# A change to a kernel

A Trainium2 kernel in raw Bass. Each change is traced through the code before it is run; then its result is given, and at the end why.

## The inputs

From the reference program:

~~~python
D_MODEL = 1024
BATCH = 1
SEQ = 256
DEPTH = 1
DEC_BATCH = 1
DEC_SEQ = 1024
PAST_LEN = 128
ATTN_HEADS = 8
ATTN_KV_HEADS = 2
HEAD_DIM = 64
ATTN_Q_WIDTH = ATTN_HEADS * HEAD_DIM
ATTN_KV_WIDTH = ATTN_KV_HEADS * HEAD_DIM
WINDOW = 128
ATTN_BLOCK = 128
NUM_BUCKETS = 32
MAX_DISTANCE = 128
GMLP_WIDTH = 512
GMLP_GROUPS = 4
GMLP_CHUNK = 128
SSD_INNER = 1024
SSD_HEAD_DIM = 64
SSD_HEADS = SSD_INNER // SSD_HEAD_DIM
SSD_GROUPS = 2
SSD_STATE = 128
SSD_CONV = 3
SSD_CHUNK = 128
SSD_XBC = SSD_INNER + 2 * SSD_GROUPS * SSD_STATE
N_DIR = 2
N_BRANCH = 3
FF_DIM = 4 * D_MODEL
EPS = 1e-6
NEG_INF = -1e30
IN_WIDTHS = (ATTN_Q_WIDTH, ATTN_KV_WIDTH, ATTN_KV_WIDTH, GMLP_WIDTH, GMLP_WIDTH,
             SSD_INNER, SSD_XBC, N_DIR * SSD_HEADS, N_BRANCH * D_MODEL)
IN_PROJ = sum(IN_WIDTHS)
kernel_name = 'hybrid_bidir_encoder'
~~~

The reference program's inputs, by name, type and shape:

~~~text
x_prompt: float32 [1, 256, 1024]
x_sample: float32 [1, 1024, 1024]
rel_bias: float32 [32, 8]
norm_mix_g: float32 [1, 1024]
w_in: float32 [1, 1024, 7456]
q_norm_g: float32 [1, 64]
k_norm_g: float32 [1, 64]
attn_sink: float32 [1, 8]
gmlp_ln_g: float32 [1, 512]
gmlp_ln_b: float32 [1, 512]
w_spatial: float32 [1, 4, 128, 128]
b_spatial: float32 [1, 4, 128]
conv_w: float32 [1, 3, 1536]
conv_b: float32 [1, 1536]
dt_bias: float32 [1, 2, 16]
a_log: float32 [1, 2, 16]
d_skip: float32 [1, 16]
ssd_norm_g: float32 [1, 1024]
w_up_attn: float32 [1, 512, 1024]
w_up_gmlp: float32 [1, 512, 1024]
w_up_ssd: float32 [1, 1024, 1024]
w_out: float32 [1, 1024, 1024]
norm_ff_g: float32 [1, 1024]
w_ff1: float32 [1, 1024, 4096]
w_ff2: float32 [1, 4096, 1024]
~~~

## The kernel

This version passes the check below. Parts that the changes do not touch are left out, as marked.

~~~python
from contextlib import ExitStack, contextmanager
import numpy as np
import concourse.bass as bass
from concourse import mybir
ALU = mybir.AluOpType
ACT = mybir.ActivationFunctionType
AX = mybir.AxisListType
F32 = mybir.dt.float32
F32R = mybir.dt.float32r
P = 128
D = 1024
SEQ_P, SEQ_S = 256, 1024
T = SEQ_P + SEQ_S
# ... lines 14 to 20 left out
FF = 4 * D
TPAD = T + 2 * P
_, C_K, _, _, _, C_Z, C_XBC, C_DT, C_GATE = np.cumsum(
    [0, 512, 128, 128, 512, 512, 1024, 1536, 32]).tolist()
IN_PROJ = C_GATE + 3 * D
N_QKV, N_UV, N_XBC, N_Z, N_GATE = 6, 8, 12, 8, 24
# ... lines 27 to 39 left out
GROUPS = ((0, 512), (512, 512), (1024, 256))
NG = len(GROUPS)
# ... lines 42 to 73 left out
def stage_semaphores(nc):
    used = []
    def sem(name):
        used.append(nc.alloc_semaphore(name=name))
        return used[-1]
# ... lines 79 to 85 left out
        ws = WeightStream(ctx, nc, lasting, a["w_tiles"])
# ... lines 87 to 103 left out
def three_products(pe, out, w_hi, w_lo, x_hi, x_lo, first, last):
    pe.matmul(out, w_hi, x_hi, start=first, stop=False)
    pe.matmul(out, w_lo, x_hi, start=False, stop=False)
    return pe.matmul(out, w_hi, x_lo, start=False, stop=last)
class WeightStream:
# ... lines 109 to 111 left out
        self.raw, self.hi, self.lo = sb("raw"), sb("hi", F32R), sb("lo", F32R)
# ... lines 113 to 115 left out
    def load(self, sp, s, n):
        if not (isinstance(n, int) and n < 2):
            sp.wait_ge(self.split_done, n - 1)
        src = self.tiles[n] if isinstance(n, int) else self.tiles[bass.ds(n, 1)].rearrange("o p c -> p (o c)")
        sp.dma_start(self.raw[:, s].rearrange("p k f -> p (k f)"), src).then_inc(self.raw_in[s], 16)
    def high_half(self, act, s, n):
        act.wait_ge(self.raw_in[s], n * 8 + (16 - 8 * s))
        act.activation(self.hi[:, s], self.raw[:, s], ACT.Identity).then_inc(self.hi_done, 1)
    def low_half(self, dve, s, n):
        dve.wait_ge(self.hi_done, n + 1)
        dve.tensor_tensor(self.lo[:, s], self.raw[:, s], self.hi[:, s].bitcast(F32),
                          ALU.subtract).then_inc(self.split_done, 1)
class Root:
# ... lines 129 to 134 left out
    def squares(self, act, g, ks=range(KD)):
        t0, n = GROUPS[g]
        for k in ks:
# ... lines 138 to 141 left out
            act.activation(to, self.x[:, k, t0:t0 + n], ACT.Square).then_inc(self.squared, 1)
    def add(self, dve, g, ks=range(1, KD)):
        t0, n = GROUPS[g]
# ... lines 145 to 152 left out
        t0, n = GROUPS[g]
# ... lines 154 to 165 left out
def project(nc, a, scratch, consts, ws, xn, bias, root, late, sem):
    xn_hi, xn_lo = xn
    masks, norm_g = consts["masks"], consts["norm_g"]
    with ExitStack() as ctx:
# ... lines 170 to 185 left out
        rows, grown = squares[0:32], (x_T[0:32, 7], x_T[0:32, 6])
# ... lines 187 to 190 left out
        acc = ctx.enter_context(nc.psum_tensor("acc", [P, 3, 512], F32))
        aux = ctx.enter_context(nc.psum_tensor("aux", [P, 1536], F32))
# ... lines 193 to 210 left out
        curved = sem("uv_curved")
# ... lines 212 to 236 left out
        with nc.Block() as block:
            @block.sync
            def _(sp):
                sp.dma_start(norm_g[:], a["norm_g"]).then_inc(gain_in, 16)
                ws.load(sp, 0, 0)
                for i, (g, lo, hi) in enumerate(PIECES):
                    t0, n = GROUPS[g]
                    sp.dma_start(x_T[:, lo:hi, t0:t0 + n], a["x_T"][:, lo:hi, t0:t0 + n]).then_inc(x_in[i], 16)
# ... lines 245 to 268 left out
                def store_rows(d):
                    sp.wait_ge(rows_read, d + 1)
                    sp.dma_start(scratch["ac"][:, d].rearrange("c h t -> h c t"),
                                 rows[16 * d:16 * d + 16, d].rearrange("h (c t) -> h c t", c=NT)).then_inc(rows_stored, 16)
# ... lines 273 to 275 left out
                for f in range(F_UV, F_XBC):
                    if f > F_UV:
                        ws.load(sp, f % 2, f + 4)
                    sp.wait_ge(curved, f - F_UV + 1)
# ... lines 280 to 305 left out
                for at, (lo, hi) in enumerate(((0, END[1][1]), END[2])):
                    sp.wait_ge(xbc_ready, N_XBC + 1 + at)
                    sp.dma_start(xbc_T[N_XBC - 1, :, lo:hi], x_T[:, 1, lo:hi]).then_inc(stored[1], 16)
# ... lines 309 to 405 left out
            def _(act):
# ... lines 407 to 421 left out
                def round_qk(f):
# ... lines 423 to 425 left out
                    act.activation(qk_hi[:], x_T[:, qk_slot[f % 3]], ACT.Identity).then_inc(qk_high, 1)
                def square(f):
                    act.wait_ge(evacuated, 3 * f + 3)
                    if f >= 2:
                        act.wait_ge(qk_ready, f - 1)
                    act.activation(squares[:, f % 2], x_T[:, qk_slot[f % 3]], ACT.Square).then_inc(squared, 1)
# ... lines 432 to 442 left out
                for g, (t0, n) in enumerate(GROUPS):
                    act.wait_ge(dt_full, g + 1)
                    act.activation(dt_T[:, t0:t0 + n], aux[:, t0:t0 + n], ACT.Identity).then_inc(dt_copied, 1)
# ... lines 446 to 456 left out
                def copy_rows(d):
# ... lines 458 to 464 left out
                    act.activation(rows[:, d], aux[0:32, 0:T], ACT.Identity).then_inc(rows_read, 1)
                for f in range(F_UV, F_XBC):
# ... lines 467 to 469 left out
                    act.activation(x_T[:, f % 2], x_T[:, f % 2], ACT.Gelu_apprx_tanh).then_inc(curved, 1)
# ... lines 471 to 477 left out
                    if f == 12:
                        act.wait_ge(sums_full, 1)
                        for d in range(2):
# ... lines 481 to 483 left out
                            act.activation(scan[:, :, S_SUM, 16 * d:16 * d + 16],
                                           sums_of[:, d, 1].rearrange("p (c h) -> p c h", c=NT), ACT.Identity).then_inc(sums_exp, 1)
# ... lines 486 to 497 left out
                for i, (lo, hi) in enumerate(END):
                    act.wait_ge(end_done, i + 1)
                    act.activation(x_T[:, 1, lo:hi], x_T[:, 1, lo:hi], ACT.Silu).then_inc(xbc_ready, 1)
            @block.vector
            def _(dve):
                def lower_x(g, ks=range(KD)):
                    t0, n = GROUPS[g]
                    for k in ks:
                        dve.wait_ge(x_high, g * KD + k + 1)
                        dve.scalar_tensor_tensor(xn_lo[:, k, t0:t0 + n], x_T[:, k, t0:t0 + n], norm_g[:, 0, k:k + 1],
                                                 xn_hi[:, k, t0:t0 + n].bitcast(F32), ALU.mult, ALU.subtract).then_inc(x_low, 1)
                def evacuate(out, tile, g):
                    t0, n = GROUPS[g]
                    src = aux[:, t0:t0 + n] if isinstance(tile, int) and tile == 1 else acc[:, g, 0:n]
                    dve.wait_ge(acc_full, tile * 3 + (g + 1))
                    dve.tensor_tensor(out[:, t0:t0 + n], src, root[:, t0:t0 + n], ALU.mult).then_inc(evacuated, 1)
                def normalise(f):
# ... lines 515 to 521 left out
                    dve.tensor_tensor(qk_lo[:], slot, qk_hi[:].bitcast(F32), ALU.subtract).then_inc(qk_low, 1)
# ... lines 523 to 561 left out
                def dt_end():
# ... lines 563 to 566 left out
                    dve.scalar_tensor_tensor(dt_e[:], dt_u[:], -1.0, dt_e[:], ALU.add, ALU.subtract).then_inc(dt_chain, 1)
# ... lines 568 to 572 left out
                    dve.tensor_tensor(scan[:, :, S_DT], dt_in[:], dt_e[:], ALU.subtract).then_inc(dt_chain, 1)
# ... lines 574 to 622 left out
                def conv(s, j, split):
                    raw, out = conv_raw[:, s], x_T[:, s]
                    dve.wait_ge(conv_done, j * 2 + 2)
                    for g in range(NG):
                        evacuate(raw, j + F_XBC, g)
# ... lines 628 to 634 left out
                    dve.tensor_scalar(out, raw, taps[:, s, 1:2], taps[:, s, 3:4], ALU.mult, ALU.add).then_inc(conv_step, 1)
                    dve.wait_ge(conv_step, j * 3 + 1)
                    for lo, hi in parts:
                        dve.scalar_tensor_tensor(out[:, lo + 1:hi], raw[:, lo:hi - 1], taps[:, s, 0:1], out[:, lo + 1:hi],
                                                 ALU.mult, ALU.add).then_inc(conv_step, 1)
                    dve.wait_ge(conv_step, j * 3 + 3)
                    for lo, hi in parts:
                        dve.scalar_tensor_tensor(out[:, lo:hi - 1], raw[:, lo + 1:hi], taps[:, s, 2:3], out[:, lo:hi - 1],
                                                 ALU.mult, ALU.add).then_inc(conv_done, 1)
                def last_conv():
                    s, j = 1, N_XBC - 1
                    raw, out = conv_raw[:, s], x_T[:, s]
# ... lines 647 to 650 left out
                    for i, (a0, b0) in enumerate(END):
                        evacuate(raw, j + F_XBC, i)
                        dve.wait_ge(evacuated, j * 3 + (3 * F_XBC + i + 1))
                        dve.tensor_scalar(out[:, a0:b0], raw[:, a0:b0], taps[:, s, 1:2], taps[:, s, 3:4], ALU.mult, ALU.add).then_inc(end_step, 1)
                        dve.wait_ge(end_step, 2 * i + 1)
                        pieces = [(max(a0, lo), min(b0, hi), lo, hi) for lo, hi in parts if max(a0, lo) < min(b0, hi)]
                        for a1, b1, lo, hi in pieces:
                            first = max(a1, lo + 1)
                            left = dve.scalar_tensor_tensor(out[:, first:b1], raw[:, first - 1:b1 - 1], taps[:, s, 0:1], out[:, first:b1],
# ... lines 660 to 662 left out
                        for a1, b1, lo, hi in pieces:
                            last = min(b1, hi - 1)
                            right = dve.scalar_tensor_tensor(out[:, a1:last], raw[:, a1 + 1:last + 1], taps[:, s, 2:3], out[:, a1:last],
# ... lines 666 to 675 left out
class LateTiles:
    def __init__(self, ctx, nc, sem, ws, scratch, xn):
        self.ws, self.xn, self.first = ws, xn, 0
        self.acc = ctx.enter_context(nc.psum_tensor("late_acc", [P, 2, 512], F32))
        self.out = scratch["late_T"]
        self.stored = [sem(f"late_stored{s}") for s in range(2)]
        self.full, self.read, self.curved = (sem(f"late_{w}") for w in ("full", "read", "curved"))
    def load(self, sp, s, m):
        self.ws.load(sp, s, m + (B_LATE + self.first))
    def store(self, sp, s, m, curved=False):
        if curved:
            sp.wait_ge(self.curved, m + 1)
        else:
            sp.wait_ge(self.read, m * 3 + 3)
        at = m + self.first
        dst = self.out[at] if isinstance(at, int) else self.out[bass.ds(at, 1)].rearrange("o p t -> p (o t)")
        sp.dma_start(dst, self.result[:, s]).then_inc(self.stored[s], 16)
# ... lines 693 to 701 left out
    def product(self, pe, s, m, g, ks=range(KD)):
        t0, n = GROUPS[g]
# ... lines 704 to 708 left out
        for k in ks:
            mm = three_products(pe, self.acc[:, (s + g) % 2, 0:n], self.ws.hi[:, s, k], self.ws.lo[:, s, k],
# ... lines 711 to 713 left out
    def read_out(self, act, s, m, g):
        t0, n = GROUPS[g]
# ... lines 716 to 718 left out
        act.activation(self.result[:, s, t0:t0 + n], self.acc[:, (s + g) % 2, 0:n], ACT.Identity).then_inc(self.read, 1)
    def read_out_with(self, dve, s, m, g, root):
        t0, n = GROUPS[g]
# ... lines 722 to 726 left out
    def silu(self, act, s, m):
        act.wait_ge(self.read, m * 3 + 3)
        act.activation(self.result[:, s], self.result[:, s], ACT.Silu).then_inc(self.curved, 1)
class RelativeBias:
# ... lines 731 to 758 left out
    def store_rows(self, sp):
        sp.wait_ge(self.filled, 1)
        for lo in (0, P + T):
            for kind in range(2):
                sp.dma_start(self.scratch["k_halves"][kind, :, lo:lo + P], self.zeros[:]).then_inc(self.pads_out, 16)
            sp.dma_start(self.scratch["v_tok"][lo:lo + P, :], self.zeros[:]).then_inc(self.pads_out, 16)
# ... lines 765 to 778 left out
def attention_and_gmlp(nc, a, scratch, consts, bias, x_root, late, sem):
# ... lines 780 to 782 left out
    with ExitStack() as ctx:
# ... lines 784 to 815 left out
        (small_in, shifted, shift_ok, turned, summed, mean, sq, var, ginv, root, vn, mixed, scaled, gated) = (
            sem("g_" + n) for n in ("small_in", "shifted", "shift_ok", "turned", "summed", "mean", "sq", "var", "inv",
                                    "root", "vn", "mixed", "scaled", "gated"))
# ... lines 819 to 821 left out
        with nc.Block() as block:
            @block.sync
            def _(sp):
# ... lines 825 to 835 left out
                for dst, src in ((w_sT[:], a["w_spatial_T"]), (ln_g[:], a["ln_g"]),
                                 (b_s[:].rearrange("p g t -> p (g t)"), a["b_spatial"].rearrange("o g t -> o (g t)").to_broadcast([P, E])),
                                 (ln_b[:], a["gmlp_ln_b"].to_broadcast([P, E]))):
                    sp.dma_start(dst, src).then_inc(small_in, 16)
# ... lines 840 to 842 left out
                for m in range(2):
                    late.load(sp, m, m + 2)
                    late.store(sp, m, m, True)
                def step(s, chunk, loads, gated_tile):
# ... lines 847 to 850 left out
                    late.store(sp, s, chunk + 2, gated_tile)
# ... lines 852 to 864 left out
            def _(pool):
                def load_qk(s, chunk):
# ... lines 867 to 872 left out
                    for i, to in enumerate((k_hi[0:HD], k_hi[HD:P], k_lo[0:HD], k_lo[HD:P])):
# ... lines 874 to 882 left out
            def _(pe):
                def scores(s, chunk, loads, between=lambda h: None):
                    pe.wait_ge(qk_in[s], loads)
                    for i, h in enumerate(ORDER):
# ... lines 887 to 934 left out
                def mix(s, chunk):
                    pe.wait_ge(vn, chunk + 1)
                    for g in range(G):
                        mm = pe.matmul(ps_g[:, g * P:(g + 1) * P], vt[:, s, g * P:(g + 1) * P], w_sT[:, g],
                                       start=True, stop=True)
                    mm.then_inc(mixed, 1)
                def step(s, chunk, loads, ahead):
# ... lines 942 to 947 left out
                    values(s, chunk, loads, lambda h: late.product(pe, s, chunk + 2, 2, [h]), lambda: mix(s, chunk))
# ... lines 949 to 965 left out
            def _(dve):
                def add_bias(s, chunk):
                    if not first(chunk, 2):
                        dve.wait_ge(t_full, chunk * 8 - 8)
                    for i, h in enumerate(ORDER):
# ... lines 971 to 1008 left out
                def gm_gate(s, chunk, stores):
                    dve.wait_ge(mixed, chunk + 1)
# ... lines 1011 to 1017 left out
                def step(s, chunk, stores, more=True, curved=True):
                    def read_out(g):
                        if curved:
# ... lines 1021 to 1048 left out
                for g in range(1, NG):
# ... lines 1050 to 1058 left out
            def _(act):
# ... lines 1060 to 1065 left out
                def results(s, chunk, stores, middle):
                    for h in range(HEADS):
# ... lines 1068 to 1070 left out
                        act.activation(PT[:, h % 4].rearrange("p b q -> p (b q)"), ps_t[:, h % 2, 0:W],
                                       ACT.Identity).then_inc(t_read, 1)
# ... lines 1073 to 1075 left out
                    act.activation(out[:, s].rearrange("p j q -> p (j q)"), ps_o[:], ACT.Identity).then_inc(o_read, 1)
                def gm_sum(s, chunk):
                    act.wait_ge(turned, chunk + 1)
                    act.activation(vt[:, s], ps_g[:], ACT.Identity, accum_out=gm_stat[:, s, 0:1]).then_inc(summed, 1)
                def gm_square(s, chunk):
                    act.wait_ge(mean, chunk + 1)
                    act.activation(waste[:], vt[:, s], ACT.Square, bias=gm_stat[:, s, 1:2],
# ... lines 1083 to 1086 left out
                def step(s, chunk, stores, more=True, curved=True):
                    def read_out(g):
                        if not curved:
# ... lines 1090 to 1099 left out
                    if curved:
# ... lines 1101 to 1113 left out
def state_space(nc, a, scratch, consts, late, ab, sem):
# ... lines 1115 to 1118 left out
    with ExitStack() as ctx:
# ... lines 1120 to 1172 left out
        with nc.Block() as block:
            @block.sync
            def _(sp):
# ... lines 1176 to 1179 left out
                def load_xbc(s, c, d):
                    rows = slice(8, N_XBC) if d else slice(0, N_XBC)
                    sp.dma_start(xbc[:, s, rows], scratch["xbc_T"][rows, :, bass.ds(c * P, P)].rearrange("j p t -> p j t")).then_inc(xbc_in[s], 16)
# ... lines 1183 to 1207 left out
                def store(s, n, c, d):
                    sp.wait_ge(y_out, n + 1)
                    sp.sem_inc(passed, 1)
                    if d:
                        sp.dma_start(scratch["y_T"][8:16, :, bass.ds(c * P, P)].rearrange("j p t -> p j t"),
                                     y[:, s].rearrange("p (j t) -> p j t", j=8)).then_inc(y_stored[s], 16)
                    else:
                        sp.dma_start(scratch["y_tok"][bass.ds(c, 1)].rearrange("o p d -> p (o d)"), y[:, s]).then_inc(y_stored[s], 16)
                def step(s, n, c, d, c2, d2):
# ... lines 1217 to 1242 left out
                    late.store(sp, s, n + BEFORE)
                    store(s, n, c, d)
# ... lines 1245 to 1273 left out
            def _(pe):
                def step(s, n, came, d):
# ... lines 1276 to 1303 left out
                    for j in range(8):
                        cols = slice(j * P, (j + 1) * P)
                        mm = pe.matmul(bank_a[:, cols], state[:, cols], cT[:, j // 4], start=True, stop=True)
# ... lines 1307 to 1309 left out
                    if not is_last(n):
# ... lines 1311 to 1314 left out
                        for g in range(SG):
                            cols = slice(g * 512, (g + 1) * 512)
                            mm = pe.matmul(bank_b[:, cols], b_tok[:, s, g * SN:(g + 1) * SN], x_end[:, cols], start=True, stop=True)
# ... lines 1318 to 1353 left out
            def _(act):
# ... lines 1355 to 1362 left out
                def square(s, n):
                    act.wait_ge(y_done, n + 1)
                    if not (isinstance(n, int) and n == NT):
                        act.wait_ge(sq_full, n - NT)
                    act.activation(sq[:].rearrange("p g k t -> p (g k t)"), y[:, s], ACT.Square).then_inc(squared, 1)
# ... lines 1368 to 1374 left out
                def step(s, n, d, came2, sums2, d2):
                    if not d:
# ... lines 1377 to 1381 left out
                        act.activation(x_tok[:, s], bank_a[:], ACT.Identity).then_inc(x_ready, 1)
# ... lines 1383 to 1385 left out
                    if normal:
                        square(1 - s, n - 1)
# ... lines 1388 to 1391 left out
                    if is_last(n):
# ... lines 1393 to 1396 left out
                        square(s, n)
# ... lines 1398 to 1420 left out
            def _(dve):
                dve.memset(state[:], 0.0).then_inc(state_ready, 1)
                def finish_y(s, n, d, came):
# ... lines 1424 to 1433 left out
                    else:
                        for j in range(8):
                            cols = slice(j * P, (j + 1) * P)
                            direct = dve.scalar_tensor_tensor(y[:, s, cols], xbc[:, s, j], d_col[:, j:j + 1], y[:, s, cols],
# ... lines 1438 to 1516 left out
def merge(nc, a, scratch, consts, ws, xn, ab, late_acc, sem):
    with ExitStack() as ctx:
# ... lines 1519 to 1521 left out
        m.r_hi, m.r_lo = xn
        m.h = sb("h_T", [P, KD, T])
        m.sums = sb("sums", [P, T])
        m.gates = sb("gates", [P, 3, 2, 512])
# ... lines 1526 to 1528 left out
        m.u, m.mixed = sb("u_pairs", [P, 2, 2, T]), sb("u_mixed", [P, 5, T // 2])
        m.t_hi, m.t_lo = sb("t_hi", [P, 2, T // 2], F32R), sb("t_lo", [P, 2, T // 2], F32R)
        m.acc = ctx.enter_context(nc.psum_tensor("acc6", [P, 6, 512], F32))
# ... lines 1532 to 1558 left out
class Split:
    def __init__(self, sem, name, rows, src=None, gain=None):
        self.r_hi, self.r_lo, self.src, self.gain = *rows, src, gain
# ... lines 1562 to 1564 left out
    def round(self, act, g, k, src):
        t0, n = GROUPS[g]
        scale = 1.0 if self.gain is None else self.gain[:, k:k + 1]
        act.activation(self.r_hi[:, k, t0:t0 + n], src, ACT.Identity, scale=scale).then_inc(self.high, 1)
    def remainder(self, dve, g, k, src):
        t0, n = GROUPS[g]
        dve.wait_ge(self.high, g * KD + k + 1)
        low, high = self.r_lo[:, k, t0:t0 + n], self.r_hi[:, k, t0:t0 + n].bitcast(F32)
        if self.gain is None:
            dve.tensor_tensor(low, src, high, ALU.subtract).then_inc(self.low, 1)
        else:
            dve.scalar_tensor_tensor(low, src, self.gain[:, k:k + 1], high, ALU.mult, ALU.subtract).then_inc(self.low, 1)
    def scalar(self, act, g, came=lambda k: None):
        t0, n = GROUPS[g]
        for k in range(KD):
            came(k)
            self.round(act, g, k, self.src[:, k, t0:t0 + n])
    def vector(self, dve, g):
        t0, n = GROUPS[g]
        for k in range(KD):
            self.remainder(dve, g, k, self.src[:, k, t0:t0 + n])
UP_TURNS = 2 * KD * NG
UP_UNITS = 3 * KD * NG
class UpProducts:
    def __init__(self, sem, a, scratch, ws, m, xn, ab):
        self.a, self.scratch, self.ws, self.m = a, scratch, ws, m
# ... lines 1591 to 1595 left out
        ab.src = m.merged
    def turn(self, q):
        f, g = q // NG, q % NG
        return (f, g, 2 * q, 2) if f < KD else (f, g, UP_TURNS // 2 + q, 1)
    def load_gates(self, sp, q):
        f, g, unit, parts = self.turn(q)
        t0, n = GROUPS[g]
# ... lines 1603 to 1605 left out
        sp.dma_start(self.m.gates[:, q % 3, 0:parts, 0:n],
                     self.scratch["late_T"][(1 + branch) * KD + f % KD:(branch + parts) * KD + f % KD + 1:KD, :, t0:t0 + n]
                     .rearrange("b p t -> p b t")).then_inc(self.gate_in[q % 3], 16)
    def sync(self, sp):
        m, y_T = self.m, self.scratch["y_T"]
        for g in (1, 2):
            t0, n = GROUPS[g]
# ... lines 1613 to 1617 left out
        for f in range(2 * KD):
# ... lines 1619 to 1622 left out
            for g in range(NG):
                if NG * f + g + 3 < UP_TURNS:
                    self.load_gates(sp, NG * f + g + 3)
    def tensor(self, pe):
        m, ws = self.m, self.ws
        for q in range(UP_TURNS):
            f, g, unit, parts = self.turn(q)
            t0, n = GROUPS[g]
            if g == 0:
                pe.wait_ge(ws.split_done, B_UP_AB + f + 1)
            for part in range(parts):
# ... lines 1634 to 1637 left out
                for k in ks:
# ... lines 1639 to 1642 left out
                    mm = three_products(pe, m.acc[:, u % 6, 0:n], ws.hi[:, f % 2, k], ws.lo[:, f % 2, k],
                                        m.r_hi[:, k, t0:t0 + n], m.r_lo[:, k, t0:t0 + n], k == ks[0], k == ks[-1])
                mm.then_inc(m.full, 1)
    def scalar(self, act):
        m, ws = self.m, self.ws
        def gate(q):
            if q < UP_TURNS:
                f, g, unit, parts = self.turn(q)
                act.wait_ge(self.gate_scaled, q + 1)
                at = m.gates[:, q % 3, 0:parts, 0:GROUPS[g][1]]
# ... lines 1653 to 1668 left out
    def vector(self, dve):
        m, ws = self.m, self.ws
        def scale_gate(q):
            if q < UP_TURNS:
                f, g, unit, parts = self.turn(q)
                t0, n = GROUPS[g]
                dve.wait_ge(self.gate_in[q % 3], 16 * (q // 3 + 1))
                at = m.gates[:, q % 3, 0:parts, 0:n]
# ... lines 1677 to 1683 left out
        for q in range(UP_TURNS):
            f, g, unit, parts = self.turn(q)
            t0, n = GROUPS[g]
# ... lines 1687 to 1691 left out
            for part in range(parts):
                dve.wait_ge(m.full, unit + part + 1)
                gate = m.gates[:, q % 3, part, 0:n]
# ... lines 1695 to 1702 left out
class OutProduct:
    def __init__(self, sem, a, ws, m, up, consts):
        self.a, self.ws, self.m, self.up = a, ws, m, up
        self.sq = m.gates[:, 2]
        self.squared, self.added = sem("out_squared"), sem("out_added")
        self.x_in = [sem(f"out_x_in{k}") for k in range(KD)]
        rows = (m.r_hi, m.r_lo)
        self.split = Split(sem, "merged", rows, m.merged)
        self.next = Split(sem, "hn", rows, m.h, consts["norm_g"][:, 1])
    def sync(self, sp):
        self.up.c.wait_for(sp, NG - 1, KD - 1)
# ... lines 1714 to 1717 left out
    def tensor(self, pe):
        m, ws = self.m, self.ws
        for f in range(KD):
            pe.wait_ge(ws.split_done, B_OUT + f + 1)
            for g, (t0, n) in enumerate(GROUPS):
                u = UP_UNITS + NG * f + g
                pe.wait_ge(m.read, u - 5)
                for k in range(KD):
                    if f == 0:
                        self.split.wait_for(pe, g, k)
                    mm = three_products(pe, m.acc[:, u % 6, 0:n], ws.hi[:, f % 2, k], ws.lo[:, f % 2, k],
                                        m.r_hi[:, k, t0:t0 + n], m.r_lo[:, k, t0:t0 + n], k == 0, k == KD - 1)
                mm.then_inc(m.full, 1)
    def split_scalar(self, act, g):
        act.wait_ge(self.m.full, UP_UNITS - NG + g + 1)
        act.wait_ge(self.up.added, UP_TURNS - NG + g + 1)
        self.split.scalar(act, g)
    def scalar(self, act):
        m, ws = self.m, self.ws
        for g in range(NG):
            self.split_scalar(act, g)
        for f in range(KD):
            act.wait_ge(m.full, UP_UNITS + NG * f)
            ws.high_half(act, (f + 1) % 2, B_OUT + f + 1)
            for g, (t0, n) in enumerate(GROUPS):
                i = NG * f + g
# ... lines 1744 to 1747 left out
                act.activation(to, m.h[:, f, t0:t0 + n], ACT.Square).then_inc(self.squared, 1)
                if f == KD - 1:
                    self.next.scalar(act, g)
    def vector(self, dve):
        m, ws = self.m, self.ws
        def add_squares(i):
            t0, n = GROUPS[i % NG]
# ... lines 1755 to 1759 left out
        for f in range(KD):
            if f == 0:
                for g in range(NG):
# ... lines 1763 to 1765 left out
            for g, (t0, n) in enumerate(GROUPS):
                i = NG * f + g
# ... lines 1768 to 1770 left out
                dve.tensor_tensor(hh, hh, m.acc[:, u % 6, 0:n], ALU.add).then_inc(m.read, 1)
                if i > 3:
                    add_squares(i - 1)
                if f == KD - 1:
                    self.next.vector(dve, g)
        add_squares(NG * KD - 1)
class FeedForward:
    TILES, PAIRS, HALF, UNIT = FF // P, FF // P // 2, T // 2, T // 4
    PRODUCTS = (
        ((0, 3), ALU.add, 0, ((0, 0, ALU.add), (1, 1, ALU.add))),
        ((1, 3), ALU.subtract, 4, ((0, 0, ALU.add),)),
        ((3,), None, 2, ((0, 0, ALU.add), (1, 0, ALU.add))),
        ((2, 3), ALU.add, 5, ((1, 0, ALU.add), (1, 1, ALU.subtract))),
        ((0, 1), ALU.add, 6, ((0, 0, ALU.subtract), (0, 1, ALU.add))),
# ... lines 1785 to 1790 stand in the diff
        self.acc1, self.acc2 = m.acc[:, 3:6], m.acc[:, 0:3]
        self.banks = [m.acc[:, i, 0:self.UNIT] for i in (0, 1, 2)] + [late_acc[:, i, 0:self.UNIT] for i in range(2)] + [
            m.acc[:, i, 0:self.UNIT] for i in (3, 4, 5)]
        self.full1, self.relued, self.curved, self.mixed = (sem("ff_" + n) for n in ("full1", "relued", "curved", "mixed"))
        self.mixed_out, self.plain_out = sem("ff_mixed_out"), sem("ff_plain_out")
# ... lines 1796 to 1808 stand in the diff
            "stepped", "full2", "copied", "added", "stored"))
    def step_done(self, engine, n):
        i, k = n // self.PAIRS, n % self.PAIRS
        if k < self.PAIRS - 1:
            engine.wait_ge(self.stepped, n - i + 1)
        else:
            engine.wait_ge(self.full2, 8 * (i + 1))
    def sums_until(self, n):
        return sum(len(self.PRODUCTS[j // self.PAIRS][0]) == 2 for j in range(n + 1))
    def adds_until(self, i):
        return sum(4 * len(self.PRODUCTS[j][3]) for j in range(i + 1))
    def sync(self, sp):
        ws, m, H = self.ws, self.m, self.HALF
        def store(p):
            sp.wait_ge(self.mixed, p + 1)
            sp.dma_start(self.t_ops[0:5, p].rearrange("j p t -> p j t"), m.mixed[:]).then_inc(self.mixed_out, 16)
# ... lines 1825 to 1851 stand in the diff
                         m.h[:, 4 * mh:4 * mh + 4, H * th:H * (th + 1)]).then_inc(self.stored, 16)
        for t in range(2, self.TILES):
            ws.load(sp, t % 2, B_FF + t)
            if t % 2 == 0 and t >= 4:
# ... lines 1856 to 1873 stand in the diff
                store_quarter(0, 0, self.adds_until(3) + 4)
        store_quarter(0, 1, self.adds_until(4) + 4)
        for f in range(4):
            sp.wait_ge(self.added, self.adds_until(5) + 2 * f + 2)
            sp.dma_start(self.a["out_T"][4 + f, :, H:2 * H], m.h[:, 4 + f, H:2 * H]).then_inc(self.stored, 16)
        sp.wait_ge(self.stored, 16 * 7)
    def tensor(self, pe):
        m, ws, U = self.m, self.ws, self.UNIT
        pe.sem_inc(self.relued, 3)
        def sums_of_squares():
            pe.wait_ge(self.out.added, NG * (KD - 1))
            for g, (t0, n) in enumerate(GROUPS):
                mm = pe.matmul(self.acc2[:, g, 0:n], self.consts["masks"][:, ONES], m.sums[:, t0:t0 + n], start=True, stop=True)
            mm.then_inc(self.summed, 1)
        def first_layer(s, t, very_first=False):
            pe.wait_ge(ws.split_done, t + (B_FF + 1))
            for g, (t0, n) in enumerate(GROUPS):
                pe.wait_ge(self.relued, t * NG + (g + 1))
                if very_first:
                    pe.wait_ge(m.read, UP_UNITS + NG * (KD - 1) + g + 1)
                for k in range(KD):
                    if very_first:
                        self.out.next.wait_for(pe, g, k)
                    mm = three_products(pe, self.acc1[:, g, 0:n], ws.hi[:, s, k], ws.lo[:, s, k],
                                        m.r_hi[:, k, t0:t0 + n], m.r_lo[:, k, t0:t0 + n], k == 0, k == KD - 1)
                mm.then_inc(self.full1, 1)
                if very_first and g == 1:
                    sums_of_squares()
        first_layer(0, 0, True)
        first_layer(1, 1)
        with pe.Fori(1, self.PAIRS) as pair:
            for s in range(2):
                first_layer(s, pair * 2 + s)
        pe.wait_ge(self.logged, 3)
        for n in range(self.STEPS):
            i, k = n // self.PAIRS, n % self.PAIRS
            pe.wait_ge(self.w_low, n + 1)
            pe.wait_ge(self.t_low, n + 1)
            for b, bank in enumerate(self.banks):
                if k == 0 and i:
# ... lines 1914 to 1922 stand in the diff
                mm.then_inc(self.stepped, 1)
    def scalar(self, act):
        m, ws, U = self.m, self.ws, self.UNIT
        act.wait_ge(m.full, UP_UNITS + NG * KD)
        ws.high_half(act, 1, B_FF + 1)
        act.wait_ge(self.summed, 1)
        for g, (t0, n) in enumerate(GROUPS):
            act.activation(self.root[:, t0:t0 + n], self.acc2[:, g, 0:n], ACT.Ln, scale=1.0 / D, bias=self.consts["eps"][:, 0:1]).then_inc(self.logged, 1)
        act.wait_ge(self.logged, 3)
        for g, (t0, n) in enumerate(GROUPS):
            act.activation(self.root[:, t0:t0 + n], self.root[:, t0:t0 + n], ACT.Exp, scale=-0.5).then_inc(self.rooted, 1)
        self.out.split.wait_for(act, NG - 1, KD - 1)
        def curve(s, t, split=True, reused=True, pairs=None):
            if split:
                act.wait_ge(self.full1, t * NG)
                ws.high_half(act, (s + 1) % 2, t + (B_FF + 1))
# ... lines 1939 to 1976 stand in the diff
        m, ws, H, U = self.m, self.ws, self.HALF, self.UNIT
        ws.low_half(dve, 1, B_FF + 1)
        dve.wait_ge(self.rooted, 3)
        def mix(par, pairs_out, curved):
            dve.wait_ge(self.curved, curved)
            if pairs_out is not None:
                dve.wait_ge(self.mixed_out, pairs_out)
            even, odd = m.u[:, par, 0], m.u[:, par, 1]
            for j, (x, y, op) in enumerate(((even[:, 0:H], odd[:, H:T], ALU.add), (even[:, H:T], odd[:, H:T], ALU.subtract),
                                            (odd[:, 0:H], even[:, 0:H], ALU.subtract), (even[:, 0:H], even[:, H:T], ALU.add),
                                            (odd[:, 0:H], odd[:, H:T], ALU.add))):
                last = dve.tensor_tensor(m.mixed[:, j], x, y, op)
            last.then_inc(self.mixed, 1)
        def rectify(s, t, g, used=True):
            t0, n = GROUPS[g]
            dve.wait_ge(self.full1, t * NG + (g + 1))
            if used:
                dve.wait_ge(self.curved, t * NG + (g - 1))
            dve.scalar_tensor_tensor(self.relu_of(s, g)[:, 0:n], self.acc1[:, g, 0:n], 0.0, self.root[:, t0:t0 + n],
                                     ALU.max, ALU.mult).then_inc(self.relued, 1)
        def tile(s, t, split=True, mixes=True, pairs_out=None):
            if split:
                ws.low_half(dve, (s + 1) % 2, t + (B_FF + 1))
            for g in range(NG):
                rectify(s, t, g, not (isinstance(t, int) and t * NG + g < 2))
                if g == 0 and mixes and s % 2 == 0:
                    mix((s // 2 + 1) % 2, pairs_out, t * NG)
        for t in range(4):
            tile(t, t, t > 0, t > 0, None)
# ... lines 2006 to 2020 stand in the diff
                    dve.tensor_tensor(x, x, y, op).then_inc(self.w_sum, 1)
        def result(i, j, f, of, cols):
# ... lines 2023 to 2042 stand in the diff
            result(last, 0, b // 2, bank, slice(U * (b % 2), U * (b % 2 + 1)))
_SCRATCH = {
    "q_halves": (HEADS, 2, HD, T), "k_halves": (2, P, TPAD), "v_tok": (TPAD, P), "uv_T": (N_UV, P, T), "xbc_T": (N_XBC, P, T),
    "x_tok": (NT, P, SH * SHD), "b_tok": (NT, P, SG * SN), "late_T": (N_LATE, P, T), "scan": (NT, P, N_SCAN * 32), "ac": (NT, 2, 16, P), "grown": (NT, 2, 16, P), "bias_row": (HEADS, 512), "bias_rows": (P, HEADS * 512), "root": (P, T), "y_T": (16, P, T), "y_tok": (NT, P, SH * SHD),
    "t_ops": (7, FF // P // 2, P, T // 2),
}
def lay_out(inputs):
    i = {k: np.asarray(v) for k, v in inputs.items()}
    def tiles(w, cols):
        k, n = w.shape[0] // P, len(cols) // P
        return w[:, cols].reshape(k, P, n, P).transpose(2, 1, 0, 3).reshape(n, P, k * P)
    def by_partition(v):
        return v.reshape(-1, P).T
    w_in = i["w_in"][0]
    heads = [h for j in range(HEADS // 2) for h in (j, j + HEADS // 2)]
    q_cols = np.concatenate([np.arange(HD) + HD * h for h in heads])
    cols = np.concatenate([q_cols, np.arange(C_K, C_Z), np.arange(C_XBC, C_DT), np.arange(C_Z, C_XBC),
# ... lines 2060 to 2062 left out
    w_ff2 = i["w_ff2"][0].reshape(FF // P // 2, 2, P, 2, 512).transpose(0, 2, 3, 1, 4).reshape(FF // P // 2, P, 4, 512)
    out = {
        "x_T": x.T.reshape(KD, P, T).transpose(1, 0, 2),
        "w_tiles": np.concatenate([
            tiles(w_in, cols), tiles(np.concatenate([i["w_up_attn"][0][q_cols], i["w_up_gmlp"][0]], 0), all_cols),
            tiles(i["w_up_ssd"][0], all_cols),
            tiles(i["w_out"][0], all_cols), tiles(i["w_ff1"][0], np.arange(FF))], 0),
        "w_ff2": w_ff2,
        "w_dt": w_in[:, C_DT:C_DT + 32].reshape(KD, P, 32).transpose(1, 0, 2),
# ... lines 2072 to 2098 left out
~~~

## The check

Each version is built for the chip and then run in the instruction-level simulator with its race detector on. The run must end, and the outputs must be finite and agree with the reference within bounds. A version can fail by a data race, a semaphore race, a deadlock, NaN or inf, wrong values, a read of memory that it has not written, or a refusal by the build. The simulator fills memory that was never written with NaN and refuses most reads of bytes that still belong to an earlier tile.

## Change 1, to the kernel above

~~~diff
--- before.py
+++ after.py
@@ -1785,6 +1785,7 @@
         ((0,), None, 1, ((0, 1, ALU.add), (1, 1, ALU.add))),
         ((0, 2), ALU.subtract, 3, ((1, 1, ALU.add),)))
     STEPS = len(PRODUCTS) * PAIRS
+    RING = 6
     def __init__(self, sem, a, scratch, ws, m, out, consts, late_acc):
         self.a, self.ws, self.m, self.out, self.consts, self.t_ops = a, ws, m, out, consts, scratch["t_ops"]
         self.relu, self.root = m.gates[:, 0], m.sums
@@ -1796,13 +1797,20 @@
         self.summed, self.logged, self.rooted = (sem("hn_" + n) for n in ("summed", "logged", "rooted"))
         gates = m.gates[:].rearrange("p a b n -> p (a b n)")
         mixed = m.mixed[:].rearrange("p j t -> p (j t)")
-        self.t_raw = [gates[:, 1024 + self.HALF * i:1024 + self.HALF * (i + 1)] for i in range(3)]
-        self.t_hi, self.t_lo = ([near[:, i] for i in range(2)] + [far[:, 0, self.HALF * i:self.HALF * (i + 1)] for i in range(2)]
-                                for near, far in ((m.t_hi, m.r_hi), (m.t_lo, m.r_lo)))
-        self.w_raw = [ws.raw[:, i].rearrange("p k f -> p (k f)") for i in range(2)] + [mixed[:, 1024 * i:1024 * (i + 1)] for i in range(2)]
-        self.w_hi, self.w_lo = ([t[:, i // 2, 4 * (i % 2):4 * (i % 2) + 4] for i in range(4)] for t in (ws.hi, ws.lo))
-        self.staged = m.u[:, 0].rearrange("p e t -> p (e t)").rearrange("p (f t) -> p f t", f=4)
-        self.t_in, self.w_in = [sem(f"ff_t_in{i}") for i in range(3)], [sem(f"ff_w_in{i}") for i in range(4)]
+        early = m.u[:, 0].rearrange("p e t -> p (e t)")
+        H = self.HALF
+        def far(rows, i):
+            return rows[:, i // 2, H * (i % 2):H * (i % 2 + 1)]
+        self.t_raw = [gates[:, 1024 + H * i:1024 + H * (i + 1)] for i in range(3)] + [far(m.r_lo, 8 + i).bitcast(F32) for i in range(3)]
+        self.t_hi, self.t_lo = ([near[:, i] for i in range(2)] + [far(rows, i) for i in range(4)]
+                                for near, rows in ((m.t_hi, m.r_hi), (m.t_lo, m.r_lo)))
+        self.w_raw = [ws.raw[:, i].rearrange("p k f -> p (k f)") for i in range(2)] + [
+            t[:, 1024 * i:1024 * (i + 1)] for t in (early, mixed) for i in range(2)]
+        self.w_hi, self.w_lo = ([t[:, i // 2, 4 * (i % 2):4 * (i % 2) + 4].rearrange("p f c -> p (f c)") for i in range(4)]
+                                + [far(rows, 4 + i)[:, 0:512] for i in range(2)]
+                                for t, rows in ((ws.hi, m.r_hi), (ws.lo, m.r_lo)))
+        self.staged = m.u[:, 1].rearrange("p e t -> p (e t)").rearrange("p (f t) -> p f t", f=4)
+        self.t_in, self.w_in = ([sem(f"ff_{n}_in{i}") for i in range(self.RING)] for n in "tw")
         self.t_high, self.t_low, self.w_sum, self.w_high, self.w_low = (sem("ff_" + n) for n in (
             "t_high", "t_low", "w_sum", "w_high", "w_low"))
         self.stepped, self.full2, self.copied, self.added, self.stored = (sem("ff_" + n) for n in (
@@ -1825,27 +1833,32 @@
             for e in range(2):
                 sp.dma_start(self.t_ops[5 + e, p], m.u[:, p % 2, e, H * e:H * (e + 1)]).then_inc(self.plain_out, 16)
         def load_t(n):
-            i, p = n // self.PAIRS, n % self.PAIRS
+            i, p, s = n // self.PAIRS, n % self.PAIRS, n % self.RING
             if n < 3:
                 sp.wait_ge(self.mixed_out, 16 * (p + 1))
+            elif n < self.RING:
+                sp.wait_ge(self.full1, NG * self.TILES)
             else:
-                sp.wait_ge(self.t_low, n - 2)
-            sp.dma_start(self.t_raw[n % 3], self.t_ops[self.PRODUCTS[i][2], p]).then_inc(self.t_in[n % 3], 16)
+                sp.wait_ge(self.t_low, n - self.RING + 1)
+            sp.dma_start(self.t_raw[s], self.t_ops[self.PRODUCTS[i][2], p]).then_inc(self.t_in[s], 16)
         def load_w(n):
-            i, p = n // self.PAIRS, n % self.PAIRS
+            i, p, s = n // self.PAIRS, n % self.PAIRS, n % self.RING
             quarters = self.PRODUCTS[i][0]
             if n < 2:
                 sp.wait_ge(ws.split_done, B_FF + self.TILES - 1 + n)
             elif n < 4:
+                sp.wait_ge(self.mixed, self.PAIRS - 1)
+                sp.wait_ge(self.plain_out, 32 * (self.PAIRS - 1))
+            elif n < self.RING:
                 sp.wait_ge(self.mixed_out, 16 * self.PAIRS)
             else:
-                sp.wait_ge(self.w_low, n - 3)
+                sp.wait_ge(self.w_low, n - self.RING + 1)
             if len(quarters) == 2:
                 lo, hi = quarters
                 src = self.a["w_ff2"][p, :, lo:hi + 1:hi - lo]
-                sp.dma_start(self.w_raw[n % 4].rearrange("p (q f) -> p q f", q=2), src).then_inc(self.w_in[n % 4], 16)
+                sp.dma_start(self.w_raw[s].rearrange("p (q f) -> p q f", q=2), src).then_inc(self.w_in[s], 16)
             else:
-                sp.dma_start(self.w_raw[n % 4][:, 0:512], self.a["w_ff2"][p, :, quarters[0]]).then_inc(self.w_in[n % 4], 16)
+                sp.dma_start(self.w_raw[s][:, 0:512], self.a["w_ff2"][p, :, quarters[0]]).then_inc(self.w_in[s], 16)
         def store_quarter(mh, th, adds):
             sp.wait_ge(self.added, adds)
             sp.dma_start(self.a["out_T"][4 * mh:4 * mh + 4, :, H * th:H * (th + 1)].rearrange("f p t -> p f t"),
@@ -1856,18 +1869,18 @@
                 store(t // 2 - 2)
         load_w(0)
         load_t(0)
+        store(self.PAIRS - 2)
         load_w(1)
         load_t(1)
         load_t(2)
-        for p in (self.PAIRS - 2, self.PAIRS - 1):
-            store(p)
         load_w(2)
         load_w(3)
+        load_t(3)
+        store(self.PAIRS - 1)
         sp.wait_ge(self.plain_out, 32 * self.PAIRS)
-        for n in range(3, self.STEPS):
+        for n in range(4, self.STEPS):
             load_t(n)
-            if n > 3:
-                load_w(n)
+            load_w(n)
             if n == 5 * self.PAIRS:
                 store_quarter(1, 0, self.adds_until(3))
             if n == 6 * self.PAIRS:
@@ -1914,9 +1927,9 @@
                     pe.wait_ge(self.copied, 8 * (i - 1) + b + 1)
                 elif k == 0 and b >= 5:
                     pe.wait_ge(self.relued, NG * self.TILES + b - 4)
-                f, cols = b // 2, slice(U * (b % 2), U * (b % 2 + 1))
-                mm = three_products(pe, bank, self.w_hi[n % 4][:, f], self.w_lo[n % 4][:, f],
-                                    self.t_hi[n % 4][:, cols], self.t_lo[n % 4][:, cols], k == 0, k == self.PAIRS - 1)
+                rows, cols, s = slice(P * (b // 2), P * (b // 2 + 1)), slice(U * (b % 2), U * (b % 2 + 1)), n % self.RING
+                mm = three_products(pe, bank, self.w_hi[s][:, rows], self.w_lo[s][:, rows],
+                                    self.t_hi[s][:, cols], self.t_lo[s][:, cols], k == 0, k == self.PAIRS - 1)
                 if k == self.PAIRS - 1:
                     mm.then_inc(self.full2, 1)
             if k < self.PAIRS - 1:
@@ -1939,38 +1952,48 @@
             if s % 2 == 0 and reused:
                 act.wait_ge(self.mixed, pairs)
                 act.wait_ge(self.plain_out, pairs * 32)
-            for g, (t0, n) in enumerate(GROUPS):
-                act.wait_ge(self.relued, t * NG + (g + 4))
-                act.activation(m.u[:, s // 2, s % 2, t0:t0 + n], self.relu_of(s, g)[:, 0:n], ACT.Square).then_inc(self.curved, 1)
+            for g in range(NG):
+                square(s, t, g)
+        def square(s, t, g):
+            t0, n = GROUPS[g]
+            act.wait_ge(self.relued, t * NG + (g + 4))
+            act.activation(m.u[:, s // 2, s % 2, t0:t0 + n], self.relu_of(s, g)[:, 0:n], ACT.Square).then_inc(self.curved, 1)
         for t in range(4):
             curve(t, t, t > 0, False)
         with act.Fori(1, self.TILES // 4 - 1) as four:
             for s in range(4):
                 curve(s, four * 4 + s, True, True, four * 2 + (s // 2 - 1))
-        for t in range(self.TILES - 4, self.TILES):
-            curve(t % 4, t, t < self.TILES - 1, True, t // 2 - 1)
+        for t in range(self.TILES - 4, self.TILES - 1):
+            curve(t % 4, t, True, True, t // 2 - 1)
         def copy(i):
             for b, bank in enumerate(self.banks):
                 act.wait_ge(self.full2, 8 * i + b + 1)
                 if b == 0 and i:
                     act.wait_ge(self.added, self.adds_until(i - 1))
+                elif b == 0:
+                    act.wait_ge(self.mixed, self.PAIRS)
+                    act.wait_ge(self.plain_out, 32 * self.PAIRS)
                 act.activation(self.staged[:, b // 2, U * (b % 2):U * (b % 2 + 1)], bank, ACT.Identity).then_inc(self.copied, 1)
-        act.wait_ge(self.plain_out, 32 * self.PAIRS)
         for n in range(self.STEPS):
-            i, k = n // self.PAIRS, n % self.PAIRS
-            if n >= 4:
-                if k == 3:
+            i, k, s = n // self.PAIRS, n % self.PAIRS, n % self.RING
+            if n == 0:
+                square(3, self.TILES - 1, 0)
+            if n == 2:
+                for g in range(1, NG):
+                    square(3, self.TILES - 1, g)
+            if n >= self.RING:
+                if k == self.RING - 1:
                     copy(i - 1)
-                self.step_done(act, n - 4)
+                self.step_done(act, n - self.RING)
             else:
-                act.wait_ge(self.full1, NG * (self.TILES - 1 + n // 2))
-            act.wait_ge(self.t_in[n % 3], 16 * (n // 3 + 1))
-            act.activation(self.t_hi[n % 4], self.t_raw[n % 3], ACT.Identity).then_inc(self.t_high, 1)
+                act.wait_ge(self.full1, NG * (self.TILES - (n < 2)))
+            act.wait_ge(self.t_in[s], 16 * (n // self.RING + 1))
+            act.activation(self.t_hi[s], self.t_raw[s], ACT.Identity).then_inc(self.t_high, 1)
             if len(self.PRODUCTS[i][0]) == 2:
                 act.wait_ge(self.w_sum, self.sums_until(n))
             else:
-                act.wait_ge(self.w_in[n % 4], 16 * (n // 4 + 1))
-            act.activation(self.w_hi[n % 4].rearrange("p f c -> p (f c)"), self.w_raw[n % 4][:, 0:512], ACT.Identity).then_inc(self.w_high, 1)
+                act.wait_ge(self.w_in[s], 16 * (n // self.RING + 1))
+            act.activation(self.w_hi[s], self.w_raw[s][:, 0:512], ACT.Identity).then_inc(self.w_high, 1)
     def relu_of(self, s, g):
         return self.relu[:, (s * NG + g) % 2]
     def vector(self, dve):
@@ -2006,15 +2029,12 @@
         with dve.Fori(1, self.TILES // 4 - 1) as four:
             for s in range(4):
                 tile(s, four * 4 + s, True, True, four * 32 + (8 * s - 16))
-        for t in range(self.TILES - 4, self.TILES):
-            tile(t % 4, t, t < self.TILES - 1, True, 16 * (t // 2 - 1))
-        mix(1, 16 * (self.PAIRS - 1), NG * self.TILES)
         def add_quarters(n):
             i, k = n // self.PAIRS, n % self.PAIRS
             quarters, op = self.PRODUCTS[i][0:2]
             if len(quarters) == 2:
-                dve.wait_ge(self.w_in[n % 4], 16 * (n // 4 + 1))
-                x, y = self.w_raw[n % 4][:, 0:512], self.w_raw[n % 4][:, 512:1024]
+                dve.wait_ge(self.w_in[n % self.RING], 16 * (n // self.RING + 1))
+                x, y = self.w_raw[n % self.RING][:, 0:512], self.w_raw[n % self.RING][:, 512:1024]
                 if quarters == (0, 2):
                     dve.tensor_tensor(x, y, x, op).then_inc(self.w_sum, 1)
                 else:
@@ -2023,20 +2043,34 @@
             mh, th, op = self.PRODUCTS[i][3][j]
             hh = m.h[:, 4 * mh + f, H * th + cols.start:H * th + cols.stop]
             dve.tensor_tensor(hh, hh, of, op).then_inc(self.added, 1)
+        def remainders(n):
+            s = n % self.RING
+            dve.wait_ge(self.w_high, n + 1)
+            dve.tensor_tensor(self.w_lo[s], self.w_raw[s][:, 0:512], self.w_hi[s].bitcast(F32), ALU.subtract).then_inc(self.w_low, 1)
+            dve.wait_ge(self.t_high, n + 1)
+            dve.tensor_tensor(self.t_lo[s], self.t_raw[s], self.t_hi[s].bitcast(F32), ALU.subtract).then_inc(self.t_low, 1)
+        for t in range(self.TILES - 4, self.TILES - 1):
+            tile(t % 4, t, True, True, 16 * (t // 2 - 1))
+        t = self.TILES - 1
+        rectify(3, t, 0)
         add_quarters(0)
-        for n in range(self.STEPS):
+        add_quarters(1)
+        remainders(0)
+        remainders(1)
+        for g in range(1, NG):
+            rectify(3, t, g)
+        add_quarters(2)
+        for n in range(2, self.STEPS):
             i, k = n // self.PAIRS, n % self.PAIRS
             if n + 1 < self.STEPS:
                 add_quarters(n + 1)
-            j, f = divmod(k - 4, 4)
+            j, f = divmod(k - self.RING, 4)
             if i and 0 <= j < len(self.PRODUCTS[i - 1][3]):
                 dve.wait_ge(self.copied, 8 * (i - 1) + 2 * f + 2)
                 result(i - 1, j, f, self.staged[:, f], slice(0, H))
-            dve.wait_ge(self.w_high, n + 1)
-            dve.tensor_tensor(self.w_lo[n % 4].rearrange("p f c -> p (f c)"), self.w_raw[n % 4][:, 0:512],
-                              self.w_hi[n % 4].rearrange("p f c -> p (f c)").bitcast(F32), ALU.subtract).then_inc(self.w_low, 1)
-            dve.wait_ge(self.t_high, n + 1)
-            dve.tensor_tensor(self.t_lo[n % 4], self.t_raw[n % 3], self.t_hi[n % 4].bitcast(F32), ALU.subtract).then_inc(self.t_low, 1)
+            remainders(n)
+            if n == 2:
+                mix(1, 16 * (self.PAIRS - 1), NG * self.TILES)
         last = len(self.PRODUCTS) - 1
         for b, bank in enumerate(self.banks):
             dve.wait_ge(self.full2, 8 * last + b + 1)
~~~

### Trace

1. The hunks, in order.
 - `RING = 6` is added.
 - `__init__`: `t_raw` grows to 6 slots (3 in gates, 3 in `m.r_lo`), `t_hi`/`t_lo` to 6, `w_raw` to 6 (`ws.raw`, `m.u[:, 0]`, `m.mixed`), `w_hi`/`w_lo` to 6. `staged` moves to `m.u[:, 1]`. There are 12 input semaphores instead of 7.
 - `sync`: `load_t` and `load_w` get new waits and slot indices; `store(14)` and `store(15)` move.
 - `tensor`: operands are indexed `n % 6`.
 - `scalar`: `square` is split out, tile 31's squares move into steps 0 and 2, `copy` moves to k == 5 and its first call gains waits.
 - `vector`: tile 31 is unrolled around `remainders(0)` and `remainders(1)`; `mix` of pair 15 follows `remainders(2)`; results start at k = 6.

2. Constants: TILES 32, PAIRS 16, HALF 640, UNIT 320, STEPS 112, NG 3. No new tensor is allocated, so no space sum is needed.

3. Do the slots overlap?
 - `far(rows, i)` is row `i // 2`, half `i % 2`. t operands 2 to 5 use rows 0 and 1. w operands 4 and 5 use the first 512 columns of each half of row 2.
 - `far(m.r_lo, 8 + i)` uses row 4 (both halves) and row 5 (first half).
 - Gates slots end at 1024 + 1920 = 2944 of 3072 and leave `relu` at 0:1024 alone.
 - `early` is 2560 wide and uses 2048; `mixed` is 3200 wide and uses 2048.
 - `staged` is 4 × 640 = 2560 in `m.u[:, 1]`. All are disjoint.

4. Is r_lo free when `load_t(3)` writes row 4? It waits for `full1 >= 96`, which is the last matmul of tile 31, group 2. The Trainium skill's TensorE page has matmuls complete in program order, so every first-layer read is over. The DMA writes a F32 bitcast of a F32R tensor; the ring reads those bytes only as F32, by an ACT and a DVE instruction. A producer check by the builder is not visible.

5. Is `m.u[:, 0]` free for `load_w(2)`? Pair 14 (tiles 28, 29) lives there. The waits are `mixed >= 15` and `plain_out >= 480`. The SP queue has issued stores 0 to 14 at that point, 30 plain DMAs × 16 = 480, so the count is the full total and no later DMA can fill it. Tile 31's squares go to `m.u[:, 1, 1]`. Closed.

6. Is `m.mixed` free for `load_w(4)`? It waits `mixed_out >= 256`, the full total of 16 stores, and store 15 follows the last `mix`. Closed.

7. `staged` in `m.u[:, 1]`: the first copy waits `mixed >= 16` and `plain_out >= 512`, so both the last mix and the last plain stores have read pair 15. Later copies wait for `adds_until(i - 1)`.

8. DRAM contents. `load_t(0..2)` keep their `mixed_out` waits. `load_t(3)` has none; but SP saw `mixed >= 15`, and that mix waited `mixed_out >= 224`, so stores 0 to 13 have landed. `load_t(4)` and `load_t(5)` need pairs 4 and 5, the same. `load_w(4)` sees 256 before `load_t(5)` and all later ones, so pairs 14 and 15 are safe. The plain tiles (t_ops 5 and 6) are covered by `plain_out >= 512` before n = 4.

9. Ring reuse.
 - `load_t(6)` waits `t_low >= 1`, the remainder of step 0, and `load_w(6)` waits `w_low >= 1`. At n = 111 the wait is 106, the remainder of step 105. Both match slot n - 6.
 - Act's step n waits `step_done(n - 6)`. For n = 22 that is step 16, i = 1, k = 0, `stepped >= 16`: 15 from product 0 plus one. For n = 21 it is step 15, `full2 >= 8`.
 - Input waits `16 * (n // 6 + 1)`: one DMA per slot per turn, and the next is issued only after the remainder, so one DMA is in flight per semaphore.

10. First writes of operands. Steps 0 and 1 wait `full1 >= 93`, so tile 30 is done and `ws.hi[:, 0]` is free; t slots 0 and 1 are in `m.t_hi`. Steps 2 to 5 wait 96, which frees `ws.hi[:, 1]` and rows 0 to 2. The DVE halves follow `w_high` and `t_high`, so they inherit this.

11. Could the unrolled end deadlock? By hand:
 - DVE tile 30: `low_half` brings `split_done` to B_FF + 32, mix gives `mixed` 15. Then `rectify(3, 31, 0)` needs `full1` 94; PE needs `relued >= 94`, met by tile 30 (3 initial + 91).
 - DVE `add_quarters(0)` and `(1)` need `load_w(0)`, `store(14)` and `load_w(1)`; all have their conditions met.
 - Act step 0: `square(3, 31, 0)` waits `relued >= 97` = 3 + 94. Then `t_in[0]`, `w_sum >= 1`; step 1 wants `w_sum >= 2`, already posted before `remainders(0)`.
 - DVE `remainders(0)`, `(1)`, then `rectify` g = 1 with `curved >= 93`, g = 2 with `curved >= 94`, the square done in act step 0.
 - Act step 2: squares on `relued` 98 and 99, then `w_sum >= 3` from `add_quarters(2)`, whose `load_w(2)` needs only step 5's counts.
 - DVE n = 2: `add_quarters(3)` needs `load_w(3)`, issued before `load_t(3)` on SP. Then `remainders(2)`, then mix with `curved >= 96` and `mixed_out >= 240`. SP then gets `mixed` 16 for `store(15)`.
 - DVE n = 3: `add_quarters(4)` needs `load_w(4)`, which needs `mixed_out` 256; the mix is already behind. The chain has no cycle.

12. The relu slots: `(9 + g) % 2` is 1, 0, 1. g = 1 overwrites slot 0, last used by tile 30 g = 2 (square count 93). g = 2 overwrites slot 1, used by tile 31 g = 0 (count 94). Both are the waits made.

13. PE step 0 may run before rectify g = 1 and 2. Banks 5, 6, 7 are acc1; they wait `relued >= 97, 98, 99`. Those rectifies need only `full1` 95 and 96, already posted. No collision and no cycle.

14. Copies and results. `copy(0)` runs at n = 21; PE step 16 waits for it with operands up to 20 ready. In product 0, k == 5 is n = 5, which is below RING, so no `copy(-1)`. DVE results start at k = 6 and end by k = 13. `divmod(-1, 4)` gives j = -1, rejected. `copy(1)` at n = 37 needs 8 adds, done at DVE n = 29.

15. Output stores. SP at n = 80 waits `adds_until(3)` = 28, completed at DVE n = 77; that step needs loads up to 78 only. At n = 96 the needed adds finish at n = 89. Both fit under the deeper ring.

16. Does moving `store(14)` spoil act's `plain_out >= 448` before tile 30? Store 14 still waits `mixed >= 15`, as earlier; the `load_w(1)` that preceded it needed only tile 30's split, which DVE does before that mix. Nothing ordered is lost.

17. Python and shapes: `square` is defined before any call of `curve`; `w_hi[s]` is flat 512 wide, `rows` takes 128 columns, `cols` 320, within one bank. Five more semaphores are small beside the 256 on the core, of which some are reserved, though the total cannot be formed.

18. Nothing found breaks. The riskiest new access is `load_w(2)` into `m.u[:, 0]` while pair 15 is in progress, closed by `sp.wait_ge(self.plain_out, 32 * (self.PAIRS - 1))` placed before `store(self.PAIRS - 1)`. The remaining doubt is builder treatment of the F32 view of `r_lo`. The forecast is that the version passes.

Verdict before the run: it passes the check (chance of passing: 88 in 100).

### Result

The version passed the check. It also gave the right result on a Trainium2 chip.

## Why change 1 passed

A near version deadlocked:

~~~text
DeadlockException: Deadlock detected!
simulate(): machine quiescent with 11 timeline(s) still parked — deadlock:
  Core 0: DVE waits for ACT, ACT waits for DVE.
  The program has branches, so an instruction said to be still to come may never run.
  Core 0: DVE is stuck at I-16169 (TensorTensor, kernel.py:2041): ff_w_high (Sem171) is 0 and must be >= 1. ACT I-14553 (Activation, kernel.py:1988) would add 1, but comes 4 instructions after I-14546, where ACT is stuck; 111 more instructions would add to it.
[cut]
~~~

From that version to this one:

~~~diff
--- before.py
+++ after.py
@@ -1953,7 +1953,10 @@
                 act.wait_ge(self.mixed, pairs)
                 act.wait_ge(self.plain_out, pairs * 32)
-            for g, (t0, n) in enumerate(GROUPS):
-                act.wait_ge(self.relued, t * NG + (g + 4))
-                act.activation(m.u[:, s // 2, s % 2, t0:t0 + n], self.relu_of(s, g)[:, 0:n], ACT.Square).then_inc(self.curved, 1)
+            for g in range(NG):
+                square(s, t, g)
+        def square(s, t, g):
+            t0, n = GROUPS[g]
+            act.wait_ge(self.relued, t * NG + (g + 4))
+            act.activation(m.u[:, s // 2, s % 2, t0:t0 + n], self.relu_of(s, g)[:, 0:n], ACT.Square).then_inc(self.curved, 1)
         for t in range(4):
             curve(t, t, t > 0, False)
@@ -1961,6 +1964,6 @@
             for s in range(4):
                 curve(s, four * 4 + s, True, True, four * 2 + (s // 2 - 1))
-        for t in range(self.TILES - 4, self.TILES):
-            curve(t % 4, t, t < self.TILES - 1, True, t // 2 - 1)
+        for t in range(self.TILES - 4, self.TILES - 1):
+            curve(t % 4, t, True, True, t // 2 - 1)
         def copy(i):
             for b, bank in enumerate(self.banks):
@@ -1974,4 +1977,9 @@
         for n in range(self.STEPS):
             i, k, s = n // self.PAIRS, n % self.PAIRS, n % self.RING
+            if n == 0:
+                square(3, self.TILES - 1, 0)
+            if n == 2:
+                for g in range(1, NG):
+                    square(3, self.TILES - 1, g)
             if n >= self.RING:
                 if k == self.RING - 1:
~~~

The riskiest place is the hand-over between DVE and ACT at tile 31. DVE runs `rectify(3, t, 0)`, then `remainders(0)` and `remainders(1)`, and only then the rectifies for g = 1 and 2. `remainders(0)` opens with `dve.wait_ge(self.w_high, n + 1)`, and ACT posts `w_high` in step 0.

In the near version, `curve` ran all three tile-31 squares before ACT's loop. They wait for `relued` 97, 98 and 99. DVE had posted only 97 when it stopped, since the other two rectifies stand behind `remainders`. The message matches: DVE is stuck with `ff_w_high` at 0 where 1 is needed, and the ACT instruction that would add 1 comes after the one where ACT is stuck. ACT's own wait is in the cut part; it is likely the g = 1 square, on `relued` 98.

The passing version ends `curve` at tile 30, calls `square(3, self.TILES - 1, 0)` at n == 0 and leaves g = 1 and 2 to `if n == 2:`. ACT then posts `w_high` 1 and 2 needing only `relued` 97. The deciding rule comes from the code: each engine passes its waits in program order, so the two orders must interleave without a cycle. The message confirms it.

The trace in hindsight. The forecast was right. Step 11 decided it: it walks DVE, ACT, PE and SP through tile 31 and finds `relued` 97 in ACT step 0, 98 and 99 in step 2. This is the interleaving that the near version lacked.

Step 13 is false in "Those rectifies need only `full1` 95 and 96". They also wait for `curved` 93 and 94 and stand behind both `remainders` calls, as steps 11 and 12 state. The conclusion survives, since ACT steps 0 and 1 need nothing from PE's product steps.

Steps 4 and 18 left the builder's treatment of the F32 view of `m.r_lo` open, and step 17 could not form the semaphore total. The pass settles that both build.

To carry over. When a tile's tail is interleaved with the prologue of the next loop on one engine, list the other engine's waits and posts in program order, and check that each post stands before any wait that depends on it.
